# Re-ordering the vector and scalar engine work on the first steady pair of conv-FFN quads, with a side buffer for one partial sum

A Trainium2 kernel in raw Bass, reviewed for correctness before it was run.

## The reference

~~~python
import jax, jax.numpy as jnp
from jax import lax
import numpy as np
D_MODEL = 1024
BATCH = 1
SEQ = 1024
DEPTH = 2
N_A_LAYERS = DEPTH // 2
N_B_LAYERS = DEPTH - N_A_LAYERS
CHUNK = 128
SGU_WIDTH = D_MODEL
SGU_GROUPS = 8
SGU_GROUP_DIM = SGU_WIDTH // SGU_GROUPS
HEAD_DIM = 64
N_Q_HEADS = D_MODEL // HEAD_DIM
N_KV_HEADS = 4
Q_PER_KV = N_Q_HEADS // N_KV_HEADS
WINDOW = 128
BLOCK = WINDOW
D_FF = ((8 * D_MODEL // 3 + 255) // 256) * 256
CONV_WIDTH = 3
EPS = 1e-6
kernel_name = "yoco_gmlp_swa_sink_convffn"
def rms_norm(x, g):
    xf = x.astype(jnp.float32)
    y = xf * lax.rsqrt(jnp.mean(xf * xf, axis=-1, keepdims=True) + EPS)
    return (y * g.astype(jnp.float32)).astype(x.dtype)
def alibi_slopes(n_heads):
    h = jnp.arange(1, n_heads + 1, dtype=jnp.float32)
    return jnp.exp2(-8.0 * h / n_heads)
def causal_depthwise_conv(h, w, b):
    c = h.shape[-1]
    y = lax.conv_general_dilated(
        h, w[:, None, :].astype(h.dtype), window_strides=(1,),
        padding=[(CONV_WIDTH - 1, 0)], dimension_numbers=("NWC", "WIO", "NWC"),
        feature_group_count=c)
    return y + b.astype(h.dtype)
def conv_ffn(x, g_norm, w_in, conv_w, conv_b, w_out):
    h = rms_norm(x, g_norm)
    hu = causal_depthwise_conv(h @ w_in, conv_w, conv_b)
    gate, up = jnp.split(hu, 2, axis=-1)
    return (jax.nn.silu(gate) * up) @ w_out
def chunked_sgu(x, g_norm, w_in, g_v, w_s, b_s, w_out):
    b, s, _ = x.shape
    nc = s // CHUNK
    h = rms_norm(x, g_norm)
    z = jax.nn.gelu(h @ w_in, approximate=False)
    u, v = jnp.split(z, 2, axis=-1)
    v = rms_norm(v, g_v).reshape(b, nc, CHUNK, SGU_GROUPS, SGU_GROUP_DIM)
    tril = jnp.tril(jnp.ones((CHUNK, CHUNK), dtype=bool))
    w_causal = jnp.where(tril[None], w_s, 0).astype(v.dtype)
    sv = jnp.einsum("gts,bnsgc->bntgc", w_causal, v) + b_s.T.astype(v.dtype)[None, None, :, :, None]
    y = u.reshape(b, nc, CHUNK, SGU_GROUPS, SGU_GROUP_DIM) * sv
    return y.reshape(b, s, SGU_WIDTH) @ w_out
def to_band(t):
    b, s, hk, hd = t.shape
    blk = t.reshape(b, s // BLOCK, BLOCK, hk, hd)
    prev = jnp.pad(blk[:, :-1], ((0, 0), (1, 0), (0, 0), (0, 0), (0, 0)))
    return jnp.concatenate([prev, blk], axis=2)
def shared_kv(x, g_kv, w_kv, g_k):
    b, s, _ = x.shape
    kv = rms_norm(x, g_kv) @ w_kv
    k, v = jnp.split(kv, 2, axis=-1)
    k = rms_norm(k.reshape(b, s, N_KV_HEADS, HEAD_DIM), g_k)
    v = v.reshape(b, s, N_KV_HEADS, HEAD_DIM)
    return to_band(k), to_band(v)
def swa_sink_attention(x, k_band, v_band, g_norm, w_q, g_q, sinks, w_o):
    b, s, _ = x.shape
    nb = s // BLOCK
    q = (rms_norm(x, g_norm) @ w_q).reshape(b, s, N_Q_HEADS, HEAD_DIM)
    q = rms_norm(q, g_q).reshape(b, nb, BLOCK, N_KV_HEADS, Q_PER_KV, HEAD_DIM)
    logits = jnp.einsum("bntkgd,bnskd->bnkgts", q, k_band).astype(jnp.float32)
    logits = logits * (HEAD_DIM ** -0.5)
    t_idx = jnp.arange(BLOCK)[:, None]
    j_idx = jnp.arange(2 * BLOCK)[None, :]
    dist = t_idx + BLOCK - j_idx
    in_window = (dist >= 0) & (dist < WINDOW)
    first_blk = (jnp.arange(nb) == 0)[:, None, None] & (j_idx < BLOCK)[None]
    mask = in_window[None] & ~first_blk
    slopes = alibi_slopes(N_Q_HEADS).reshape(N_KV_HEADS, Q_PER_KV)
    bias = -slopes[:, :, None, None] * dist.astype(jnp.float32)[None, None]
    logits = jnp.where(mask[None, :, None, None], logits + bias[None, None], -jnp.inf)
    sink = sinks.astype(jnp.float32).reshape(N_KV_HEADS, Q_PER_KV)[None, None, :, :, None, None]
    m = jnp.maximum(jnp.max(logits, axis=-1, keepdims=True), sink)
    p = jnp.exp(logits - m)
    denom = jnp.sum(p, axis=-1, keepdims=True) + jnp.exp(sink - m)
    p = (p / denom).astype(v_band.dtype)
    o = jnp.einsum("bnkgts,bnskd->bntkgd", p, v_band).reshape(b, s, N_Q_HEADS * HEAD_DIM)
    return o @ w_o
def setup_inputs(seed: int = 0) -> dict:
    key = jax.random.key(seed)
    ks = jax.random.split(key, 20)
    def nrm(k, shape, scale):
        return jax.random.normal(k, shape, jnp.float32) * scale
    def gain(k, shape):
        return 1.0 + 0.1 * jax.random.normal(k, shape, jnp.float32)
    qd = N_Q_HEADS * HEAD_DIM
    return {
        "x": nrm(ks[0], (BATCH, SEQ, D_MODEL), 1.0),
        "a_norm": gain(ks[1], (N_A_LAYERS, D_MODEL)),
        "a_w_in": nrm(ks[2], (N_A_LAYERS, D_MODEL, 2 * SGU_WIDTH), D_MODEL ** -0.5),
        "a_v_norm": gain(ks[3], (N_A_LAYERS, SGU_WIDTH)),
        "a_w_s": nrm(ks[4], (N_A_LAYERS, SGU_GROUPS, CHUNK, CHUNK), CHUNK ** -0.5),
        "a_b_s": gain(ks[5], (N_A_LAYERS, SGU_GROUPS, CHUNK)),
        "a_w_out": nrm(ks[6], (N_A_LAYERS, SGU_WIDTH, D_MODEL), SGU_WIDTH ** -0.5),
        "f_norm": gain(ks[7], (DEPTH, D_MODEL)),
        "f_w_in": nrm(ks[8], (DEPTH, D_MODEL, 2 * D_FF), D_MODEL ** -0.5),
        "f_conv_w": nrm(ks[9], (DEPTH, CONV_WIDTH, 2 * D_FF), CONV_WIDTH ** -0.5),
        "f_conv_b": nrm(ks[10], (DEPTH, 2 * D_FF), 0.02),
        "f_w_out": nrm(ks[11], (DEPTH, D_FF, D_MODEL), D_FF ** -0.5),
        "kv_norm": gain(ks[12], (D_MODEL,)),
        "w_kv": nrm(ks[13], (D_MODEL, 2 * N_KV_HEADS * HEAD_DIM), D_MODEL ** -0.5),
        "k_norm": gain(ks[14], (HEAD_DIM,)),
        "b_norm": gain(ks[15], (N_B_LAYERS, D_MODEL)),
        "b_w_q": nrm(ks[16], (N_B_LAYERS, D_MODEL, qd), D_MODEL ** -0.5),
        "b_q_norm": gain(ks[17], (N_B_LAYERS, HEAD_DIM)),
        "b_sinks": nrm(ks[18], (N_B_LAYERS, N_Q_HEADS), 1.0),
        "b_w_o": nrm(ks[19], (N_B_LAYERS, qd, D_MODEL), qd ** -0.5),
    }
def reference(x, a_norm, a_w_in, a_v_norm, a_w_s, a_b_s, a_w_out,
              f_norm, f_w_in, f_conv_w, f_conv_b, f_w_out,
              kv_norm, w_kv, k_norm,
              b_norm, b_w_q, b_q_norm, b_sinks, b_w_o):
    k_band = None
    v_band = None
    for layer in range(DEPTH):
        if layer < N_A_LAYERS:
            i = layer
            x = x + chunked_sgu(x, a_norm[i], a_w_in[i], a_v_norm[i], a_w_s[i], a_b_s[i], a_w_out[i])
        else:
            j = layer - N_A_LAYERS
            x = x + swa_sink_attention(x, k_band, v_band, b_norm[j], b_w_q[j], b_q_norm[j],
                                       b_sinks[j], b_w_o[j])
        x = x + conv_ffn(x, f_norm[layer], f_w_in[layer], f_conv_w[layer], f_conv_b[layer],
                         f_w_out[layer])
        if layer == N_A_LAYERS - 1:
            k_band, v_band = shared_kv(x, kv_norm, w_kv, k_norm)
    return x
_drawn_inputs = setup_inputs
def setup_inputs(seed=0):
    import zlib
    import numpy as np
    out = dict(_drawn_inputs(seed))
    spreads = {}
    factors = {'f_conv_b': 3.245, 'k_norm': 3.597, 'b_norm': 3.514, 'b_q_norm': 3.514, 'b_sinks': 8.0}
    for name, (base, spread) in spreads.items():
        noise = np.random.default_rng([zlib.crc32(name.encode()), seed]).standard_normal(out[name].shape)
        drawn = base * np.exp(spread * noise) if base else spread * noise
        out[name] = __import__('jax').numpy.asarray(drawn.astype(out[name].dtype))
    for name, factor in factors.items():
        out[name] = (out[name] * factor).astype(out[name].dtype)
    return out
~~~

## The kernel before

This version passed the check below.

Parts that the change does not touch are left out, as marked.

~~~python
from contextlib import ExitStack
import concourse.bass as bass
from concourse import mybir
P = 128
D = 1024
T = 1024
KT = D // P
NCH = T // P
HALF = T // 2
HD = 64
NKV = 4
QPK = 4
FF = 2816
FT = FF // P
PAIRS = FT // 2
HB = 1024
RING = 2
EPS = 1e-6
MASKED = 1e30
ALU = mybir.AluOpType
ACT = mybir.ActivationFunctionType
F32 = mybir.dt.float32
F32R = mybir.dt.float32r
AX_X = mybir.AxisListType.X
COL_A_NORM = 0
COL_F_NORM = COL_A_NORM + KT
COL_KV_NORM = COL_F_NORM + 2 * KT
COL_B_NORM = COL_KV_NORM + KT
COL_A_V = COL_B_NORM + KT
COL_QG = COL_A_V + KT
COL_KG = COL_QG + 1
COL_SINK = COL_KG + 1
COL_CONV = COL_SINK + 16
N_PARAM = COL_CONV + 2 * 4 * 2 * FT
R_BANK = ((6, 7), (2, 5), (6, 7), (2, 5))
SPREAD_AT = {0: 0, 1: 2, 3: 4}
LOADS_BEFORE_KV = 4 * KT // 2
ADDED = (0, 14, 30, 44)
OUTS_A = 2 * KT
COLS_A = D // 512
COLS_ALL = (D + 2 * NKV * HD + D) // 512
TILES_A = KT // 2
BANKS_A = OUTS_A // 2
BANKS_B = BANKS_A + NKV * KT
ARENA = 212800
SUB = 4 * P
RING_F = 7
LEAD = 5
QUADS = 2 * PAIRS
STEPS = 7 * PAIRS
PLAIN_W = 8
PLAIN_P = 16
FW_IN = PLAIN_W + 7 * (QUADS - 2)
FW = FW_IN + STEPS
PROD_IN = PLAIN_P + 7 * (QUADS - 2)
PROD_F = PROD_IN + STEPS
COPIES = 8 + 2 * (QUADS - 2)
ADDS = 5 * (QUADS - 2)
LOADS_F = QUADS // 2
B11, B21, T1, T4, B22, T2, T3, B12 = range(8)
SUMS = ("S1", "S2", "S3", "S4")
RAW = {"A11": 0, "A12": 1, "A22": 3}
PRODUCTS = {"P1": ("A11", B11, 0, True), "P6": ("S2", T2, 1, True), "P2": ("A12", B21, 0, False),
            "P7": ("S3", T3, 1, False), "P5": ("S1", T1, 2, True), "P4": ("A22", T4, 1, False),
            "P3": ("S4", B22, 2, False)}
ORDER = ("P1", "P6", "P2", "P7", "P5", "P4", "P3")
STEADY = [(q, p) for q in range(2) for p in ORDER]
PLAIN_BANK = (((0, 1), (6, 7)), ((3, 4), (2, 1)))
PLAIN_AT = {(0, 0, 0): 1, (0, 1, 0): 2, (1, 0, 0): 3, (1, 1, 0): 4, (0, 0, 1): 5, (0, 1, 1): 6, (1, 0, 1): 7, (1, 1, 1): 8}
TOKENS_BESIDE = ((), (), (0,), (1,), (2,), (3,), (4, 5), (6, 7))
TAIL = 6 * PAIRS
BANKS_U, BANKS_V = (0, 1, 6, 7), (2, 3, 4, 5)
A12, A11, A21, A22 = range(4)
DIRECT = 10
OUT_STEPS = ("P2", "P1", "P5", "P6", "P4", "P7", "P3")
OUT_DIRECT = {0: (0, A12), 1: (PAIRS, A11), 4: (2 * PAIRS, A22)}
OUT_SUMMED = {2: 32, 3: 48, 6: 64}
OUT_TARGETS = (((0, 0, 1),), ((0, 0, 1),), ((1, 0, -1), (1, 4, 1)), ((1, 0, 1),), ((0, 4, 1),),
               ((0, 4, -1), (1, 4, -1)), ((1, 0, 1),))
OUT_ADDS = [(s, d, half, first + d, sign) for s in range(7) for d in range(4) for half, first, sign in OUT_TARGETS[s]]
TOKEN_GROUPS = ((0, 4), (4, 8), (8, PAIRS))
PRIOR = (9, 10, 13, 11, 12, 15, 16)
# ... lines 83 to 119 left out
def build(nc, x_t, w_av, w_au, w_ao, w_f_in, w_f_out, w_kv, w_q, w_o, w_s, b_s, params, c_dram, x_dram, out_t):
    ctx = ExitStack()
    with ctx:
        def sem(name):
            return ctx.enter_context(nc.semaphore(name))
        start = (nc.sbuf_base + 31) // 32 * 32
        plan = [0]
        ctx.enter_context(nc.sbuf_tensor("arena", [P, ARENA // 4], F32))
        def sb(name, shape, dt, at=None):
            size = 4
            for n in shape[1:]:
# ... lines 131 to 217 left out
        banks = ctx.enter_context(nc.psum_tensor("banks", [P, 8, HALF], F32))
        def flat(b0, n):
            return banks[:, b0:b0 + n, :].rearrange("p b t -> p (b t)")
        def z_part(q, r, h):
            return xT[:, 0, 4 * q + 2 * r + h, :]
        def z_row(q, r):
# ... lines 224 to 352 left out
        def _(sp):
# ... lines 354 to 372 left out
            sp.dma_start(bs_bc[:, :, :].rearrange("p g t -> p (g t)"),
                         b_s.rearrange("(a n) -> a n", a=1).broadcast_to([P, HB])).then_inc(bs_landed, 16)
            def looped(first, trips, body, strides):
                with sp.Fori(first, first + trips) as i:
                    for c, st in zip(use, strides):
# ... lines 378 to 381 left out
            def pairs(w, n):
                def body(i):
                    load(0, w[i * 2])
                    load(1, w[i * 2 + 1])
# ... lines 386 to 389 left out
            def x_save(layer, half):
                for b in range(2):
                    sp.wait_ge(out_free[b], (BANKS_B if layer else BANKS_A) - (0 if half else KT // 2))
                sp.dma_start(x_dram[half].rearrange("p k t -> p (k t)"),
                             xT[:, half, :, :].rearrange("p k t -> p (k t)")).then_inc(x_saved[half], 16)
            def quad(q, src, splits=None):
                if splits is not None:
                    sp.wait_ge(fw_ready, splits)
# ... lines 398 to 402 left out
            def ffn(layer):
                w0, d0 = FW * layer - 6, FT * layer
                w2, p2 = FW * layer + FW_IN, PROD_F * layer + PROD_IN
                def store(i, r):
                    done = i * 2 + (d0 + 2 - r)
                    to = c_dram[bass.ds(i * 2 + (d0 + r), 1), :, :].rearrange("a p t -> (a p) t")
                    sp.wait_ge(c_done, done)
                    sp.dma_start(to, y_row(1, r)).then_inc(c_stored[r], 16)
                c0, f0 = STEPS * layer, 36 * layer
                def direct(m):
# ... lines 413 to 521 left out
        def _(pool):
# ... lines 523 to 559 left out
            def out_sums(layer):
                p2, w2 = PROD_F * layer + PROD_IN, FW * layer + FW_IN
                sums, s3s = 64 * layer, 32 * layer
                def block(g, b):
                    k0, k1 = TOKEN_GROUPS[g]
                    return w_f_out[layer * PAIRS + k0:layer * PAIRS + k1, :, b * SUB:(b + 1) * SUB].rearrange("k p c -> p k c")
                def tiles(to, g):
                    k0, k1 = TOKEN_GROUPS[g]
                    return to[:, k0:k1, :]
# ... lines 569 to 599 left out
            nc.gpsimd.iota(dist[:, :, :], pattern=[[-P, 2], [-1, P]], base=P, channel_multiplier=1,
                           allow_small_or_imprecise_dtypes=True).then_inc(consts_done, 1)
            pool.wait_ge(consts_done, 4)
            nc.gpsimd.affine_select(out=dist[:, 0, :], in_=dist[:, 0, :], compare_op=ALU.is_gt, fill=MASKED,
# ... lines 604 to 618 left out
            def q_lower(j, n, off):
                pool.wait_ge(q2_hi_done, blk.now(off))
                nc.gpsimd.tensor_tensor(q2[:, :, 1, :],
                                        q_sb[:, bass.ds(j, 1), n, :].rearrange("p a (h d) -> p (a h) d", d=HD),
                                        q2[:, :, 0, :].bitcast(F32), ALU.subtract).then_inc(q2_ready, 1)
            def v_lower(j, part):
                t = slice(4 * part, 4 * part + 4)
                pool.wait_ge(vd_hi_done, vds.add())
# ... lines 627 to 661 left out
        def _(act):
# ... lines 663 to 675 left out
            def root(norm, half):
                c = slice(4 * half, 4 * half + 4)
                act.wait_ge(rec_done, 2 * norm + half + 1)
                nc.scalar.activation(small[:, 2, c], small[:, 3, c], ACT.Sqrt).then_inc(root_done, 1)
            def loop(first, trips, counts, body):
                with act.Fori(first, first + trips) as i:
                    for c, st in counts:
# ... lines 683 to 741 left out
            def vn_upper(n):
                act.wait_ge(vf_done, n)
                nc.scalar.activation(vn_hi[:, :, :], nrm[:, 0, :].rearrange("p (n c) -> p n c", c=P),
                                     ACT.Copy).then_inc(vn_hi_done, 1)
            def gate(s):
# ... lines 747 to 750 left out
            def mixed(g):
                act.wait_ge(mix_full, g_n.add())
                nc.scalar.activation(nrm[:, 1, :].rearrange("p (n t) -> p n t", t=P),
                                     flat(4, 4).rearrange("p (n t) -> p n t", t=2 * P)[:, :, P:2 * P],
                                     ACT.Copy, scale=par[:, bass.ds(g + COL_A_V, 1)]).then_inc(mix_gain, 1)
# ... lines 756 to 814 left out
            def kv_upper(half, k):
                act.wait_ge(f_added, final(half, k))
                if half == 0 and k == 0:
                    act.wait_ge(c_ready, 5 * PAIRS)
                    act.wait_ge(fw_ready, FW_IN + TAIL)
                if half and k >= 5:
                    act.wait_ge(prod_full, PROD_F)
                nc.scalar.activation(h_hi_b[:, k, half * HALF:(half + 1) * HALF], xT[:, half, k, :],
                                     ACT.Copy).then_inc(h_hi_done, 1)
            def ffn(layer, norm):
                w0, p0, e0, m0 = FW * layer - 6, PROD_F * layer + 2, ADDS * layer - 10, COPIES * layer + 4
                d0, s0, k0 = FT * layer, 4 * (QUADS - 2) * layer - 8, 2 * QUADS * layer
                p2 = PROD_F * layer + PROD_IN
                conv = COL_CONV + layer * 8 * FT
                def upper(i, n, second=False):
                    q, p = STEADY[n % 14]
                    source = PRODUCTS[p][0]
                    if second and n < RING_F:
                        act.wait_ge(prod_full, PROD_F * layer + PRIOR[n])
                    else:
                        act.wait_ge(prod_full, i * 14 + (p0 + n - RING_F + 1))
                    if source in RAW:
                        act.wait_ge(raw_landed[q], i * 16 + 16 * (LOADS_F * layer + n // 14 + 1))
                    else:
                        act.wait_ge(sums_done, i * 8 + (s0 + 8 * (n // 14) + 4 * q + SUMS.index(source) + 1))
                    nc.scalar.activation(fw_hi[n % RING_F], weight(q, source), ACT.Copy).then_inc(fw_hi_done, 1)
                def plain_copy(q, r, half):
                    act.wait_ge(prod_full, PROD_F * layer + 8 * half + (2 + 2 * q if half else 4 * q) + r + 3)
                    nc.scalar.activation(z_part(q, r, half), banks[:, PLAIN_BANK[q][half][r], :],
                                         ACT.Copy).then_inc(z_copied, 1)
                def copy(i, q, r, product):
                    act.wait_ge(prod_full, product)
                    act.wait_ge(taps_done, i * 4 + (k0 + 2 * q - 2 - r))
                    nc.scalar.activation(z_part(q, r, 0), banks[:, 3 * q, :], ACT.Copy).then_inc(z_copied, 1)
                def tap(i, q, r, plain=False):
                    if plain:
                        act.wait_ge(z_copied, COPIES * layer + PLAIN_AT[q, r, 1])
                    else:
                        act.wait_ge(z_added, i * 10 + (e0 + 5 * q + (4 if r else 5)))
                        if r == 0:
                            act.wait_ge(z_copied, i * 4 + (m0 + 2 * q + 2))
                        if q:
                            act.wait_ge(c_stored[r], i * 16 + 16 * PAIRS * layer)
                        else:
                            act.wait_ge(c_done, i * 2 + (d0 - r))
                    tile = i * 2 + (q * FT + r)
                    nc.scalar.activation(y_row(q, r), z_row(q, r), ACT.Identity,
                                         bias=par[:, bass.ds(tile + (conv + 6 * FT), 1)],
                                         scale=par[:, bass.ds(tile + (conv + 4 * FT), 1)]).then_inc(tap_first, 1)
                def silu(i, r):
                    act.wait_ge(taps_done, i * 4 + (k0 + 2 - r))
                    nc.scalar.activation(y_row(0, r), y_row(0, r), ACT.Silu).then_inc(silu_done, 1)
                def body(i, more=True, second=False):
                    for q in range(2):
                        n = 7 * q
                        end = i * 14 + (p0 + n)
                        upper(i, n + 5, second)
                        tap(i - 1 + q, 1 - q, 0, q == 0 and second)
                        copy(i, q, 1, end + 1)
                        upper(i, n + 6, second)
                        if q == 0:
                            upper(i, 7)
                        elif more:
                            upper(i, 14)
                        if q:
                            silu(i, 1)
                        if second and q == 0:
                            silu(0, 1)
                            silu(0, 0)
                        copy(i, q, 0, end + 3)
                        for m in range(3):
                            if q == 0:
                                upper(i, 8 + m)
                            elif more:
                                upper(i, 15 + m)
                            elif m < 2:
                                out_upper(m)
                            else:
                                gated_upper(0)
                                gated_upper(1)
                            if q and m == 0:
                                silu(i, 0)
                        if q == 0:
                            upper(i, 11)
                        elif more:
                            upper(i, 18)
                        else:
                            out_upper(2)
                        tap(i, q, 1)
                w2 = FW * layer + FW_IN
                def out_upper(n):
                    s, k = n // PAIRS, n % PAIRS
# ... lines 907 to 933 left out
                def out_phase():
                    gated_upper(2)
                    out_upper(3)
                    tap(PAIRS - 1, 1, 0)
                    out_upper(4)
                    for m in range(1, STEPS):
                        if m + 2 < STEPS:
                            gated_upper(m + 2)
                        n = split_at(m)
                        if n is not None and n < STEPS:
                            out_upper(n)
                        if layer == 0 and TAIL <= m < TAIL + KT:
                            kv_upper(0, m - TAIL)
                        if layer == 0 and TAIL + KT <= m < TAIL + KT + 2:
                            if m == TAIL + KT:
                                act.wait_ge(prod_full, p2 + TAIL - 1)
# ... lines 950 to 962 left out
                for t in (T1, T4):
                    for k in range(4):
                        token_upper(layer, t, k)
                upper(1, 0, True)
                upper(1, 1, True)
                act.wait_ge(prod_full, PROD_F * layer + 12)
                for t in (T2, T3):
# ... lines 970 to 973 left out
                for n in (2, 3, 4):
                    upper(1, n, True)
                act.wait_ge(x_saved[1], 16 * (layer + 1))
                tap(0, 0, 1, True)
                tap(0, 0, 0, True)
                for r in range(2):
                    plain_copy(1, r, 1)
                tap(0, 1, 1, True)
                body(1, True, True)
                with act.Fori(2, PAIRS - 1) as i:
                    body(i)
                body(PAIRS - 1, False)
                out_phase()
            ffn(0, 1)
# ... lines 988 to 994 left out
            def head_squares(s):
                if heads.some():
                    act.wait_ge(hms_done, heads.now())
                nc.scalar.activation(nrm[:, 0:2, :].rearrange("p a n -> p (a n)"), flat(4 * s, 4),
                                     ACT.Square).then_inc(hsq_done, 1)
            def head_root():
# ... lines 1001 to 1041 left out
            def o_upper(m, off=0):
# ... lines 1043 to 1047 left out
                last.then_inc(o_hi_done, 1)
            def v_upper(j, part):
                t = slice(4 * part, 4 * part + 4)
                nc.scalar.activation(vd_hi[:, t, :, :], twice(vv_sb[:, t, bass.ds(j * HD, HD)]),
# ... lines 1052 to 1137 left out
        def _(dve):
# ... lines 1139 to 1175 left out
            def token_root(norm, half, row):
                c = slice(4 * half, 4 * half + 4)
                dve.wait_ge(root_done, 2 * norm + half + 1)
                refine(small[:, row, c], small[:, 2, c], small[:, 1, c], small[:, 3, c])
            def loop(first, trips, counts, body):
                with dve.Fori(first, first + trips) as i:
                    for c, st in counts:
                        c.enter(i, st, first)
                    body(i)
                    for c, st in counts:
                        c.leave(trips)
# ... lines 1187 to 1195 left out
            def x_lower(half, k):
                tok = slice(half * HALF, (half + 1) * HALF)
                dve.wait_ge(h_hi_done, 8 * half + k + 1)
                nc.vector.scalar_tensor_tensor(out=h_lo_a[:, k, tok], in0=xT[:, half, k, :],
# ... lines 1200 to 1226 left out
            cols = [Count(1), Count(1)]
            v_sq = nrm[:, 0:2, :].rearrange("p a (n c) -> p (a n) c", c=256)
            for cb in range(4):
                s = cb % 2
# ... lines 1231 to 1245 left out
            def normalised(g, n):
                vf = nrm[:, 0, :].rearrange("p (n c) -> p n c", c=P)
                nc.vector.tensor_tensor(vf, v_sb[:, :, bass.ds(g * P, P)],
                                        small[:, 2, 0:NCH].unsqueeze(2).broadcast_to([P, NCH, P]),
# ... lines 1250 to 1253 left out
            def mixed(g, s, between=nothing):
                dve.wait_ge(mix_gain, g_n.add())
                m = nrm[:, 1, :].rearrange("p (n t) -> p n t", t=P)
                nc.vector.scalar_tensor_tensor(
                    out=m, in0=flat(4, 4).rearrange("p (n t) -> p n t", t=2 * P)[:, :, 0:P],
# ... lines 1259 to 1322 left out
                dve.wait_ge(sq_done, i * 2 + (16 + 8 * half + s + 1))
                dve.wait_ge(sq_added, i * 2 + (ADDED[1] + 8 * half + s - 1))
                nc.vector.tensor_tensor(acc[:, half, :], acc[:, half, :], sqs[:, s, :],
                                        ALU.add).then_inc(sq_added, 1)
            def o_body(i):
                for s in range(2):
                    o_add(i, s, 0)
                    split(s)
            loop(0, 4, [(use[0], 1), (use[1], 1)] + [(c, 1) for c in outs], o_body)
            for dt in range(KT):
                o_add(dt // 2, dt % 2, 1)
                if dt < KT - 2:
                    split(dt % 2)
                if dt == 0:
                    mean_square(1, 0)
                    for b in range(4):
                        block_lower(0, b)
                    diagonals(1, 0)
                for k in TOKENS_BESIDE[dt]:
                    scaled(0, 1, 0, k)
                    if k:
                        token_lower(0, (B11, B21)[(k - 1) // 4], (k - 1) % 4)
            token_lower(0, B21, 3)
            def ffn(layer, norm, beside, ending):
                w0, p0, e0, m0 = FW * layer - 6, PROD_F * layer + 2, ADDS * layer - 10, COPIES * layer + 4
                d0, k0 = FT * layer, 2 * QUADS * layer
                w2, p2 = FW * layer + FW_IN, PROD_F * layer + PROD_IN
                conv = COL_CONV + layer * 8 * FT
                def lower(i, n):
                    q, p = STEADY[n % 14]
                    dve.wait_ge(fw_hi_done, i * 14 + (w0 + n + 1))
                    nc.vector.tensor_tensor(fw_lo[n % RING_F], weight(q, PRODUCTS[p][0]),
                                            fw_hi[n % RING_F].bitcast(F32), ALU.subtract).then_inc(fw_ready, 1)
                def u2(i, q, end):
                    dve.wait_ge(prod_full, end)
                    dve.wait_ge(z_copied, i * 4 + (m0 + 2 * q + 1))
                    nc.vector.tensor_tensor(z_part(q, 0, 1), banks[:, 3 * q + 1, :], z_part(q, 1, 0),
                                            ALU.subtract).then_inc(z_added, 1)
                def u3(i, q, end):
                    dve.wait_ge(prod_full, end)
                    nc.vector.tensor_tensor(z_part(q, 1, 1), banks[:, 3 * q + 1, :], z_part(q, 1, 0),
                                            ALU.subtract).then_inc(z_added, 1)
                def c22(i, q, end):
                    dve.wait_ge(prod_full, end)
                    dve.wait_ge(z_added, i * 10 + (e0 + 5 * q + 2))
                    nc.vector.tensor_tensor(z_part(q, 1, 1), z_part(q, 1, 1), banks[:, 3 * q + 2, :],
                                            ALU.subtract).then_inc(z_added, 1)
                def c21(i, q, end):
                    dve.wait_ge(prod_full, end)
                    nc.vector.tensor_tensor(z_part(q, 1, 0), banks[:, 3 * q + 1, :], z_part(q, 1, 0),
                                            ALU.subtract).then_inc(z_added, 1)
                def c12(i, q, end):
                    dve.wait_ge(prod_full, end)
                    nc.vector.tensor_tensor(z_part(q, 0, 1), banks[:, 3 * q + 2, :], z_part(q, 0, 1),
                                            ALU.subtract).then_inc(z_added, 1)
                def tap_1(i, q, r):
                    dve.wait_ge(tap_first, i * 4 + (k0 + 2 * q + 2 - r))
                    y, z = y_row(q, r), z_row(q, r)
                    link(nc.vector.scalar_tensor_tensor(
                        out=y[:, 1:T], in0=z[:, 0:T - 1],
                        scalar=par[:, bass.ds(i * 2 + (q * FT + r + conv + 2 * FT), 1)],
                        in1=y[:, 1:T], op0=ALU.mult, op1=ALU.add))
                def tap_2(i, q, r):
                    y, z = y_row(q, r), z_row(q, r)
                    nc.vector.scalar_tensor_tensor(
                        out=y[:, 2:T], in0=z[:, 0:T - 2],
                        scalar=par[:, bass.ds(i * 2 + (q * FT + r + conv), 1)],
                        in1=y[:, 2:T], op0=ALU.mult, op1=ALU.add).then_inc(taps_done, 1)
                def product(i, r):
                    dve.wait_ge(silu_done, i * 2 + (d0 + 2 - r))
                    dve.wait_ge(taps_done, i * 4 + (k0 + 4 - r))
                    nc.vector.tensor_tensor(y_row(1, r), y_row(1, r), y_row(0, r), ALU.mult).then_inc(c_done, 1)
                def body(i, more=True, second=False):
                    for q in range(2):
                        n = 7 * q
                        end = i * 14 + (p0 + n)
                        j, o = i - 1 + q, 1 - q
                        def split(s):
                            if q == 0 or s < 2:
                                lower(i, n + s + 5)
                            elif more:
                                lower(i, n + s + 5)
                            elif s == 3:
                                out_lower(0)
                            elif s == 4:
                                gated_lower(0)
                                out_lower(1)
                            elif s == 5:
                                gated_lower(1)
                                out_lower(2)
                            elif s == 6:
                                gated_lower(2)
                        if q or not second:
                            c12(j, o, end)
                        split(0)
                        tap_1(j, o, 1)
                        split(1)
                        tap_2(j, o, 1)
                        u2(i, q, end + 2)
                        split(2)
                        tap_1(j, o, 0)
                        split(3)
                        tap_2(j, o, 0)
                        u3(i, q, end + 4)
                        split(4)
                        if q == 0:
                            product(i - 1, 1)
                        c22(i, q, end + 5)
                        split(5)
                        if q == 0:
                            product(i - 1, 0)
                        c21(i, q, end + 6)
                        split(6)
                c0, f0 = STEPS * layer, 36 * layer
                def out_lower(n):
                    hi, lo = out_slot(n)
                    if n == TAIL:
                        dve.wait_ge(c_ready, c0 + 5 * PAIRS + 9)
                    dve.wait_ge(fw_hi_done, w2 + n + 1)
                    nc.vector.tensor_tensor(lo, out_weight(n), hi.bitcast(F32), ALU.subtract).then_inc(fw_ready, 1)
                def gated_lower(n):
                    dve.wait_ge(c_hi_done, c0 + n + 1)
                    nc.vector.tensor_tensor(tok_lo[n % 3], out_token(n), tok_hi[n % 3].bitcast(F32),
                                            ALU.subtract).then_inc(c_ready, 1)
                def token_sum(n):
                    s, k = n // PAIRS, n % PAIRS
                    g = min(k // 4, 2)
# ... lines 1450 to 1478 left out
                def out_phase():
                    i = PAIRS - 1
                    c12(i, 1, p2)
                    out_lower(3)
                    tap_1(i, 1, 1)
                    tap_2(i, 1, 1)
                    product(i, 1)
                    gated_lower(3)
                    out_lower(4)
                    tap_1(i, 1, 0)
                    gated_lower(4)
                    tap_2(i, 1, 0)
                    out_lower(5)
                    product(i, 0)
                    for m in range(2, STEPS):
                        if 2 < m < STEPS - 2:
# ... lines 1495 to 1497 left out
                        late = 5 if m < 2 * PAIRS else 0
                        if m >= PAIRS and 1 <= m % PAIRS - late <= 4:
                            out_add(m // PAIRS - 1, m % PAIRS - late - 1)
                        n = split_at(m)
                        if n is not None and n < STEPS:
                            out_lower(n)
                        if m >= TAIL:
                            beside(m - TAIL)
                    for d in range(4):
                        out_add(6, d)
                for b in (4, 5):
                    block_lower(layer, b)
                mean_square(norm, 1)
                diagonals(norm, 1)
                for b in (6, 7):
                    block_lower(layer, b)
                for k in range(KT):
                    scaled(layer, norm, 1, k)
                    if k:
                        token_lower(layer, (B12, B22)[(k - 1) // 4], (k - 1) % 4)
                token_lower(layer, B22, 3)
                for t, a, b, op in ((T1, B11, B12, ALU.subtract), (T3, B12, B22, ALU.subtract),
                                    (T2, B22, T1, ALU.add), (T4, B21, T2, ALU.subtract)):
                    for m in range(4):
                        if t != T1:
                            dve.wait_ge(t_sums, 16 * layer + sum_at(t, m) - 4)
                        nc.vector.tensor_tensor(t_f32(t, m), t_f32(a, m), t_f32(b, m), op).then_inc(t_sums, 1)
                for t in (T1, T4):
                    for k in range(4):
                        token_lower(layer, t, k)
                lower(1, 0)
                lower(1, 1)
                for t in (T2, T3):
                    for k in range(4):
                        token_lower(layer, t, k)
                for n in (2, 3, 4):
                    lower(1, n)
                for r in (1, 0):
                    tap_1(0, 0, r)
                    tap_2(0, 0, r)
                body(1, True, True)
                loop(2, PAIRS - 3, [(steps, 4)], body)
                body(PAIRS - 1, False)
                out_phase()
                ending()
            def kv_lower(half, k):
                tok = slice(half * HALF, (half + 1) * HALF)
                if half == 0 and k == 0:
                    dve.wait_ge(fw_ready, FW_IN + TAIL)
                    dve.wait_ge(c_ready, TAIL)
                dve.wait_ge(h_hi_done, 16 + 8 * half + k + 1)
                nc.vector.tensor_tensor(h_lo_b[:, k, tok], xT[:, half, k, :], h_hi_b[:, k, tok].bitcast(F32),
                                        ALU.subtract).then_inc(h_ready[k % 2], 1)
            def beside_0(m):
                if m < KT:
                    kv_lower(0, m)
                elif m < KT + 2:
                    split(m - KT)
            def ending_0():
                for k in range(KT):
                    kv_lower(1, k)
                for half in range(2):
                    for k in range(1, KT):
                        add_square(2, k, half)
            ffn(0, 1, beside_0, ending_0)
            heads = Count()
            def head_norm(s, dst):
                n = heads.add()
                dve.wait_ge(hsq_done, n)
                link(nc.vector.tensor_reduce(small[:, 1, :],
                                             nrm[:, 0:2, :].rearrange("p a (h d) -> p (a h) d", d=HD),
                                             AX_X, ALU.add))
                link(nc.vector.tensor_tensor(by_token(small[:, 1, :]), by_token(small[:, 1, :]), r_square, ALU.mult))
                link(nc.vector.tensor_scalar(small[:, 1, :], small[:, 1, :], EPS, None, ALU.add))
                nc.vector.reciprocal(small[:, 3, :], small[:, 1, :]).then_inc(hms_done, 1)
                dve.wait_ge(hroot, n)
# ... lines 1574 to 1611 left out
            def o_lower(m, off=0):
                dve.wait_ge(o_hi_done, blk.now(off - 2))
                o_ps = banks[:, 7, :].rearrange("p (m e t) -> p m e t", m=2, e=2)
                for e in range(2):
                    part = slice(e * HD, (e + 1) * HD)
                    last = nc.vector.tensor_tensor(o_lo[part, :, m * P:(m + 1) * P], o_ps[part, :, e, :],
                                                   o_hi[part, :, m * P:(m + 1) * P].bitcast(F32), ALU.subtract)
                last.then_inc(o_ready, 1)
            def add_step_outs(n, which=(0, 1)):
# ... lines 1621 to 1628 left out
            def core(j):
                sinks = par[:, COL_SINK + j * QPK:COL_SINK + (j + 1) * QPK]
                dve.wait_ge(bias_done, grp.now())
                for n in range(NCH):
                    block, more = NCH * j + n, j + 1 < NKV
                    b0 = 1 if n == 0 else 0
                    dve.wait_ge(lg_full, blk.now(1))
# ... lines 1636 to 1645 left out
                    dve.wait_ge(lg_done, blk.now(1))
                    link(nc.vector.tensor_scalar(negm, top, -1.0, None, ALU.mult))
                    nc.vector.tensor_tensor(sink_arg, negm, sinks, ALU.add).then_inc(negm_done, 1)
                    if block >= 2:
                        p_lower((n - 2) % NCH)
                    if block >= 3:
                        o_lower((n - 3) % NCH)
                    outs_now = j > 0 or n == 7
                    if outs_now:
                        add_step_outs(n, (0,))
# ... lines 1656 to 1658 left out
                    if outs_now:
                        add_step_outs(n, (1,))
                    if more and n == 7:
                        keys_lower()
                    blk.add()
# ... lines 1664 to 1704 left out
        def _(pe):
            use = [Count() for _ in range(RING)]
            def loop(first, trips, counts, body):
                with pe.Fori(first, first + trips) as i:
                    for c, st in counts:
                        c.enter(i, st, first)
                    body(i)
                    for c, st in counts:
                        c.leave(trips)
# ... lines 1714 to 1719 left out
            def spread(norm, half):
                pe.wait_ge(diag_done, SPREAD_AT[norm] + half + 1)
                nc.tensor.matmul(banks[:, R_BANK[norm][half], :], ones[:, :], acc[:, half, :], start=True,
                                 stop=True).then_inc(r_full, 1)
            def h_wait(norm, half, k):
                pe.wait_ge(h_ready[k % 2], 8 * norm_at(norm) + 4 * half + k // 2 + 1)
# ... lines 1726 to 1729 left out
            cols = [Count(1), Count(1)]
            def columns(s, h_hi, h_lo, norm=None, beside={}):
                pe.wait_ge(cols_free[s], cols[s].now())
                def piece(n, k):
# ... lines 1734 to 1858 left out
            def ffn(layer, norm):
# ... lines 1860 to 1885 left out
                plain(1, 1, 1)
                def part(n, q, p, k):
                    t, bank, start = PRODUCTS[p][1:]
                    f = slice(k * P, (k + 1) * P)
# ... lines 1890 to 1896 left out
                for n in range(14):
# ... lines 1898 to 1911 left out
                    mm.then_inc(prod_full, 1)
                def body(i):
                    for n in range(14):
                        q, p = STEADY[n]
# ... lines 1916 to 1979 left out
            def logits(n, off):
# ... lines 1981 to 1988 left out
                mm.then_inc(lg_full, 1)
            def weighted(m, off=0, wait_o=True):
                pe.wait_ge(pT_ready, blk.now(off - 1))
                if wait_o:
# ... lines 1993 to 2001 left out
                mm.then_inc(o_full, 1)
            def p_transpose(m, prior=True):
                pe.wait_ge(p_done, blk.now())
                if prior:
# ... lines 2006 to 2078 left out
def kernel(**inputs):
# ... lines 2080 to 2097 left out
    params = np.concatenate(
        [per_tile(a["a_norm"]), per_tile(a["f_norm"]), per_tile(a["kv_norm"]), per_tile(a["b_norm"]),
         per_tile(a["a_v_norm"]), np.tile(a["b_q_norm"].reshape(HD, 1), (2, 1)),
         np.tile(a["k_norm"].reshape(HD, 1), (2, 1)), np.tile(a["b_sinks"].reshape(1, -1), (P, 1)), *conv], 1)
# ... lines 2102 to 2118 left out
    for name, array in arrays.items():
        feeds[f"in_{name}"] = np.ascontiguousarray(array)
        args.append(nc.dram_tensor(f"in_{name}", array.shape, F32, kind="ExternalInput").ap())
    args.append(nc.dram_tensor("c_scratch", (2 * FT, P, T), F32).ap())
    args.append(nc.dram_tensor("x_scratch", (2, P, KT, HALF), F32).ap())
    args.append(nc.dram_tensor("out_t", (D, T), F32, kind="ExternalOutput").ap())
# ... lines 2125 to 2128 left out
~~~

## The change

The first Strassen pair after the plain products used to wait behind the quad 0 convolution taps of pair 0, because its partial sums land in the same z rows. The change gives the vector engine a hand-written schedule, `second_quads`, which interleaves the adds of pair 1 with the taps of pairs 0 and 1, the products of pair 0 and the weight splits of pairs 1 and 2. The first quad's U2 sum goes into `nrm[:, 2, 0:HALF]` until `c12` consumes it, so the z row under it can still be tapped. On the scalar engine, the copy for the second quad moves ahead of `tap(i, 0, 0)` so that the new order can proceed.

~~~diff
--- before.py
+++ after.py
@@ -868,10 +868,14 @@
                     for q in range(2):
                         n = 7 * q
                         end = i * 14 + (p0 + n)
                         upper(i, n + 5, second)
-                        tap(i - 1 + q, 1 - q, 0, q == 0 and second)
-                        copy(i, q, 1, end + 1)
+                        if second and q:
+                            copy(i, q, 1, end + 1)
+                            tap(i, 0, 0)
+                        else:
+                            tap(i - 1 + q, 1 - q, 0, second)
+                            copy(i, q, 1, end + 1)
                         upper(i, n + 6, second)
                         if q == 0:
                             upper(i, 7)
                         elif more:
@@ -1352,12 +1356,13 @@
                     q, p = STEADY[n % 14]
                     dve.wait_ge(fw_hi_done, i * 14 + (w0 + n + 1))
                     nc.vector.tensor_tensor(fw_lo[n % RING_F], weight(q, PRODUCTS[p][0]),
                                             fw_hi[n % RING_F].bitcast(F32), ALU.subtract).then_inc(fw_ready, 1)
-                def u2(i, q, end):
+                aside = nrm[:, 2, 0:HALF]
+                def u2(i, q, end, to=None):
                     dve.wait_ge(prod_full, end)
                     dve.wait_ge(z_copied, i * 4 + (m0 + 2 * q + 1))
-                    nc.vector.tensor_tensor(z_part(q, 0, 1), banks[:, 3 * q + 1, :], z_part(q, 1, 0),
+                    nc.vector.tensor_tensor(z_part(q, 0, 1) if to is None else to, banks[:, 3 * q + 1, :], z_part(q, 1, 0),
                                             ALU.subtract).then_inc(z_added, 1)
                 def u3(i, q, end):
                     dve.wait_ge(prod_full, end)
                     nc.vector.tensor_tensor(z_part(q, 1, 1), banks[:, 3 * q + 1, :], z_part(q, 1, 0),
@@ -1370,11 +1375,12 @@
                 def c21(i, q, end):
                     dve.wait_ge(prod_full, end)
                     nc.vector.tensor_tensor(z_part(q, 1, 0), banks[:, 3 * q + 1, :], z_part(q, 1, 0),
                                             ALU.subtract).then_inc(z_added, 1)
-                def c12(i, q, end):
+                def c12(i, q, end, part=None):
                     dve.wait_ge(prod_full, end)
-                    nc.vector.tensor_tensor(z_part(q, 0, 1), banks[:, 3 * q + 2, :], z_part(q, 0, 1),
+                    nc.vector.tensor_tensor(z_part(q, 0, 1), banks[:, 3 * q + 2, :],
+                                            z_part(q, 0, 1) if part is None else part,
                                             ALU.subtract).then_inc(z_added, 1)
                 def tap_1(i, q, r):
                     dve.wait_ge(tap_first, i * 4 + (k0 + 2 * q + 2 - r))
                     y, z = y_row(q, r), z_row(q, r)
@@ -1391,9 +1397,47 @@
                 def product(i, r):
                     dve.wait_ge(silu_done, i * 2 + (d0 + 2 - r))
                     dve.wait_ge(taps_done, i * 4 + (k0 + 4 - r))
                     nc.vector.tensor_tensor(y_row(1, r), y_row(1, r), y_row(0, r), ALU.mult).then_inc(c_done, 1)
-                def body(i, more=True, second=False):
+                def second_quads():
+                    end, end_1 = p0 + 14, p0 + 21
+                    tap_1(0, 0, 1)
+                    tap_2(0, 0, 1)
+                    lower(1, 5)
+                    u2(1, 0, end + 2, aside)
+                    tap_1(0, 0, 0)
+                    tap_2(0, 0, 0)
+                    u3(1, 0, end + 4)
+                    lower(1, 6)
+                    c22(1, 0, end + 5)
+                    tap_1(0, 1, 1)
+                    lower(1, 7)
+                    tap_2(0, 1, 1)
+                    c21(1, 0, end + 6)
+                    lower(1, 8)
+                    product(0, 1)
+                    c12(1, 0, end_1, aside)
+                    lower(1, 9)
+                    tap_1(0, 1, 0)
+                    lower(1, 10)
+                    tap_2(0, 1, 0)
+                    u2(1, 1, end_1 + 2)
+                    lower(1, 11)
+                    product(0, 0)
+                    lower(1, 12)
+                    tap_1(1, 0, 1)
+                    u3(1, 1, end_1 + 4)
+                    lower(1, 13)
+                    tap_2(1, 0, 1)
+                    c22(1, 1, end_1 + 5)
+                    lower(1, 14)
+                    tap_1(1, 0, 0)
+                    c21(1, 1, end_1 + 6)
+                    lower(1, 15)
+                    tap_2(1, 0, 0)
+                    for n in (16, 17, 18):
+                        lower(1, n)
+                def body(i, more=True):
                     for q in range(2):
                         n = 7 * q
                         end = i * 14 + (p0 + n)
                         j, o = i - 1 + q, 1 - q
@@ -1411,10 +1455,9 @@
                                 gated_lower(1)
                                 out_lower(2)
                             elif s == 6:
                                 gated_lower(2)
-                        if q or not second:
-                            c12(j, o, end)
+                        c12(j, o, end)
                         split(0)
                         tap_1(j, o, 1)
                         split(1)
                         tap_2(j, o, 1)
@@ -1531,12 +1574,9 @@
                     for k in range(4):
                         token_lower(layer, t, k)
                 for n in (2, 3, 4):
                     lower(1, n)
-                for r in (1, 0):
-                    tap_1(0, 0, r)
-                    tap_2(0, 0, r)
-                body(1, True, True)
+                second_quads()
                 loop(2, PAIRS - 3, [(steps, 4)], body)
                 body(PAIRS - 1, False)
                 out_phase()
                 ending()
~~~

## The check

The check is the build for the chip, then a run in the instruction-level simulator with its race detector on. The run must end, and the outputs must be finite and agree with the reference within bounds. The ways it can end:

A. it passes
B. a data race: two accesses to the same memory (SBUF, PSUM or DRAM) that nothing orders, a PSUM bank conflict among them
C. a semaphore race: a wait that different increments can meet, or an increment or clear that is not ordered with a wait and can change what the wait sees
D. deadlock or hang: instructions wait on each other for ever, whether the build finds the cycle, the simulator stops, or the run times out
E. NaN or inf turns up in an output or on the way
F. wrong values: finite, but they differ from the reference by more than the check allows
G. a read of memory that was never written or still holds another tile's data, or an access out of bounds
H. the build refuses the kernel: no space, an operand or instruction that the hardware rules do not allow, or a check of the builder such as low-precision accumulation
I. the chip stops the program with an error

## The review, before the run

Counts below are per layer: P = `prod_full` − PROD_F·layer, so the plain phase ends at P=16.

**Sequence counts.**
- `z_added` still rises in the order u2, u3, c22, c21, c12 for quad 0 (1 to 5), then u2, u3, c22, c21 for quad 1 (6 to 9). `body(2)` opens with c12(1,1), which is 10.
- `taps_done` order is unchanged: (0,0,1), (0,0,0), (0,1,1), (0,1,0), (1,0,1), (1,0,0).
- Lowers 5 to 18 each appear once and ascend.
- There are two products and six linked `tap_1`, as before. The `steps` count entering `loop(2, PAIRS - 3, [(steps, 4)], body)` is therefore unchanged.
- On the scalar engine the orders of `tap_first`, `z_copied` and `silu_done` are unchanged. Only a copy and a tap, on different semaphores, swap places.

**Deadlock walk.**
- u2(1,0) needs P≥18 and `z_copied`≥9. That copy needs `taps_done`≥1, which is already given.
- u3 needs P7, which needs u2. c22 needs P5, whose split 4 is already made. c21 needs P4, which needs lower 5 and u3. c12 needs P3, which needs lower 6 and c22. All of these come earlier in the new order.
- lower 8 sits behind `silu(0, 0)` on the scalar engine, which needs `taps_done`≥2. `tap_2(0, 0, 0)` is earlier.
- u2(1,1) needs `z_copied`≥11, from copy(1,1,1). Ahead of it, tap(1,0,1) needs `z_added`≥4 and `c_done`≥1; both c21(1,0) and product(0,1) are earlier.
- tap(1,0,0) needs `c_done`≥2, but product(0,0) now follows u2(1,1). The old scalar order would have locked here; the swapped copy removes that cycle.
- lower 13 follows tap(1,0,0), after product(0,0). lower 15 follows silu(1,1), which needs taps 5. lower 16 follows silu(1,0), which needs taps 6. All are satisfied.

**z rows.**
- u2(1,0) no longer touches row (0,0), which is still being tapped.
- u3(1,0) writes z_part(0,1,1). Its predecessor's wait on `z_copied` implies `taps_done`≥1.
- c12(1,0) writes z_part(0,0,1) after product(0,1) has waited for taps 3.
- u3(1,1) is covered by `z_copied`≥11, which implies taps 3.
- u2(1,1) writes z_part(1,0,1) directly behind `tap_2(0, 1, 0)`, which reads it. The old wait on taps 4 inside product(0,0) no longer lies between them. This is a write after a read on one in-order engine, not the read-after-write that the Trainium skill's VectorE page calls unsafe. The scalar reader is covered by `tap_first`≥4.

**y rows.** tap(1,0,r) waits on `c_done`. tap(1,1,1) waits on `c_stored`. Both are unchanged.

**The side buffer.** u2 writes `aside` and c12 reads it. Between them c22 waits for `z_added`≥2, so the write has completed. The shape is [128, 512] on both sides, and the uses of `nrm[:, 0:2, :]` suggest a third row exists.

**PSUM.** The `prod_full` thresholds passed by the caller match the old ones: c12 at p0+21, u2 at end+2. The tensor engine's bank releases count the same `z_added` and `z_copied`. Any release it inherited through `fw_ready` still holds: lower 15 follows c21(1,0) and lower 18 follows c12(1,0).

**Numerics.** The operands and their order in each subtract are the same.

**Least trusted place.** `aside = nrm[:, 2, 0:HALF]` trusts that this part of the arena is free. The arena is packed: tokens, z/y rows, split rings and raw weights nearly fill 212800 bytes, so `nrm` probably shares space with something. The declaration is not shown. Choosing row 2 looks deliberate, and by P≥18 all plain reads are over, so a slot freed by the plain phase would be safe. An overlap with a live weight or sum buffer could show as a race.

Chances: A 68%, B 13%, C 2%, D 5%, E 1%, F 6%, G 3%, H 2%, I 0%.
Forecast: A

## The result

The version failed with a data race.

~~~text
RaceCondition: Single-core race (core 0)
WRITE(xT_49) without proper synchronization with prior op READ(xT_49) which is DVE instruction #287, but this WRITE is only synchronized with DVE instructions through #285.
Prior Instruction I-4646 : DVE TensorScalarPtr out=[dt.float32@xT_49_set+6146:[[8192, 128], [1, 1022]]] in=[dt.float32@xT_49_set+2048:[[8192, 128], [1, 1022]], dt.float32@par_50_set+88:[[418, 128], [1, 1]], dt.float32@xT_49_set+6146:[[8192, 128], [1, 1022]]] op0=AluOpType.mult reverse0=False op1=AluOpType.add reverse1=False apply_transpose=False is_tensor_scalar_addr=False is_scalar_tensor_tensor=True is_tensor_tensor_scan=False negate_second_output=False  update:S[taps_done]++1
Current Instruction I-4649 : DVE TensorTensor wait:S[z_copied]>=11 out=[dt.float32@xT_49_set+2560:[[8192, 128], [1, 512]]] in=[dt.float32@banks_set+2048:[[4096, 128], [1, 512]], dt.float32@xT_49_set+3072:[[8192, 128], [1, 512]]] op=AluOpType.subtract  update:S[z_added]++1
~~~

## The repair

A later version passed the same check. Against the failing version:

~~~diff
--- before.py
+++ after.py
@@ -1414,18 +1414,19 @@
                     tap_2(0, 1, 1)
                     c21(1, 0, end + 6)
                     lower(1, 8)
                     product(0, 1)
                     c12(1, 0, end_1, aside)
                     lower(1, 9)
                     tap_1(0, 1, 0)
                     lower(1, 10)
                     tap_2(0, 1, 0)
+                    dve.wait_ge(taps_done, k0 + 4)
                     u2(1, 1, end_1 + 2)
                     lower(1, 11)
                     product(0, 0)
                     lower(1, 12)
                     tap_1(1, 0, 1)
                     u3(1, 1, end_1 + 4)
                     lower(1, 13)
                     tap_2(1, 0, 1)
                     c22(1, 1, end_1 + 5)
~~~

## Why

**The two instructions.** Both can be read off the tool message.

- The prior read is `tap_2(0, 1, 0)` in layer 0. Its scalar sits at `par` column 88. `COL_CONV` is 66 and `FT` is 22, so with i=0, q=1, r=0 the index `i * 2 + (q * FT + r + conv)` gives 88. Its input starts at xT element 2048, which is `z_row(1, 0)`. It reads 1022 elements, 2048 to 3069.
- The current write is `u2(1, 1, end_1 + 2)`. It waits for `z_copied` at 11, since i·4 + m0 + 2q + 1 = 4 + 4 + 2 + 1. It reads bank 4, which is `banks[:, 3 * q + 1, :]` with q=1. It writes 512 elements from 2560, which is `z_part(1, 0, 1)`, the second half of the row the tap reads.

So this is a write after a read inside the vector engine. The shared bytes are elements 2560 to 3069 of each partition.

**What ordered them before.** In the old `body(1, True, True)`, the pass with q=0 ran `product(i - 1, 0)`, that is `product(0, 0)`. Its line `dve.wait_ge(taps_done, i * 4 + (k0 + 4 - r))` waits for k0+4. In layer 0, k0 is 0, and `taps_done` rises in the order (0,0,1), (0,0,0), (0,1,1), (0,1,0). The value 4 is therefore the completion of `tap_2(0, 1, 0)`. `u2(1, 1)` came later, in the pass with q=1, so it inherited this order from a wait written for another purpose.

**What the change did.** `second_quads` places `tap_2(0, 1, 0)` directly before `u2(1, 1, end_1 + 2)` and moves `product(0, 0)` behind it. The only waits left between the two are u2's own:

- `z_copied` ≥ 11 is the scalar engine's `copy(1, 1, 1, …)`. That copy waits for `taps_done` ≥ 4 + k0 + 2 − 2 − 1 = 3, which is `tap_2(0, 1, 1)`, one tap too early.
- `prod_full` ≥ end_1+2 did not bring the order either, because the message counts the write as synchronised only through #285.

If the detector's numbers count vector engine instructions, #287 is the tap, #286 is `lower(1, 10)` and #285 is `tap_1(0, 1, 0)`. The last of these is wrapped in `link`, which would fit a wait there. The body of `link` is not printed, so this part is inference.

**The repair.** One line does all of it: `dve.wait_ge(taps_done, k0 + 4)` before `u2(1, 1, end_1 + 2)`. Reaching k0+4 needs `tap_2(0, 1, 0)` to have finished, reads included, so the write is really ordered behind the read. It is a real dependency made explicit, not a way of hiding the pair from the detector. It cannot lock, because the increment comes from an instruction already issued earlier on the same queue. The rest of the schedule, the side buffer `aside` and the swapped scalar copy are untouched, and the later version passes with them. The overlap of `aside` with other live data, which the review doubted, was therefore not a fault the check found.

The reported race is in layer 0. The repaired function serves both layers through k0, and layer 1 has the same order.

## On a chip

Nothing shown settles this. The Trainium skill's VectorE page measures stale results for a read after a write between consecutive vector instructions with no semaphore, and says that a following instruction which is not held can start early, but it gives no measurement for a write after a read of this kind. The code left the order to engine timing, so the wait is needed for a guarantee, while actual corruption on a chip is not shown.

## The review in hindsight

The review found the exact pair and then dismissed it: "The old wait on taps 4 inside product(0,0) no longer lies between them. This is a write after a read on one in-order engine, not the read-after-write that the Trainium skill's VectorE page calls unsafe." It assumed that program order on the vector queue is enough for a write after a read. The page names one unsafe case; it does not declare the other safe, and the check's detector asks for a completion that something waits on.

The review did not hold to its own standard. For `u3(1,0)`, `c12(1,0)` and `u3(1,1)` it closed the same kind of hazard by naming a `taps_done` value, 1, 3 and 3. For `u2(1,1)` it had the number needed, 4, and only 3 available through `z_copied` ≥ 11. That gap of one, with `product(0, 0)` printed after `u2(1, 1, end_1 + 2)`, showed the missing order before any run.

It then named `aside` as the least trusted place and gave B only 13%. The work on deadlock, counts and the side buffer fits the passing repair, which changed none of it.

## What to carry to other kernels

When instructions are re-ordered, list the waits that each one used to inherit from earlier instructions, and check that every inherited wait still comes first. A wait written for one operand may be the only thing ordering another buffer. Treat a write after a read on one compute engine as unordered until a counted completion or an explicit drain covers it: where no drain lies between, write down the value that the read's increment reaches, and the largest value implied by the writer's waits and by those ahead of it on its queue. Here a shortfall of one was a race to this check, even though the two instructions stand next to each other on the same queue.
